# Two-layer trunk: gated delta-rule mixing, attention, and feed-forward blocks

A Trainium2 kernel in Tile, and a series of changes to it. Each change is traced through the code, then its result is given.

The kernel streams 204 weight units from DRAM through three `raw` slots; ScalarE and the Vector engine split each into an F32R high and low part, held in nine `hi`/`lo` slots, and the PE multiplies these with the split activations. The first layer projects keys, queries, values and gates in the order of `ORDER`, applies a short convolution with Silu, and runs a two-chunk delta rule whose triangular blocks are inverted in `blocks` and `doubling`. Work behind each projection is a generator job; `tick` issues ready operations by priority against a modelled clock, and named marks with `wait` fix the order where the code needs one. Large intermediates share the tag `b8` with nine slots, so a tile's first write must find an unused slot or one whose release depends on neither that write nor work held behind it. Semaphores between engines come from the framework's dependency tracking, in the order of issue.

## The inputs

The reference program's inputs, by name, type and shape:

~~~text
x: float32 [1, 256, 1024]
a_w_in: float32 [1, 1024, 4112]
a_conv: float32 [1, 4, 3072]
a_a_log: float32 [1, 8]
a_dt_bias: float32 [1, 8]
a_norm_g: float32 [1, 128]
a_w_out: float32 [1, 1024, 1024]
b_w_qkv: float32 [1, 1024, 3072]
b_w_out: float32 [1, 1024, 1024]
c_w_in: float32 [0, 1024, 6144]
c_gn_g: float32 [0, 2048]
c_w_out: float32 [0, 2048, 1024]
f_w13: float32 [2, 1024, 5632]
f_w2: float32 [2, 2816, 1024]
ln1_g: float32 [2, 1024]
ln1_b: float32 [2, 1024]
ln2_g: float32 [2, 1024]
ln2_b: float32 [2, 1024]
~~~

## The kernel

This version passes the check below. Parts that the changes do not touch are left out, as marked.

~~~python
import heapq
import math
from collections import deque
from contextlib import ExitStack
import numpy as np
import concourse.bass as bass
import concourse.tile as tile
from concourse import mybir
from concourse._compat import with_exitstack
F32 = mybir.dt.float32
F32R = mybir.dt.float32r
AF = mybir.ActivationFunctionType
OP = mybir.AluOpType
AX = mybir.AxisListType
P = 128
D = 1024
SEQ = 256
NT = SEQ // P
KT = D // P
H = 8
HC = 2 * H
DFF = 2816
NFF = DFF // P
ALPHA = 4.0 ** 0.25
SCALE = 128.0 ** -0.5
NEG = -1e30
UCOLS = 1024
NB8 = 9
NT2 = 6
NRAW = 3
NHL = 9
NUNIT = 204
NWARM = 8
NSMALL = 56
LAT = 0.13
SLACK_PE = 0.0
DELTA = 0.1
EPS = 0.0
GET_PRIO = (-3.5, 3), (2.5, 4.3), (17.5, 8.6), (19.0, 3.6), (33.5, 8.9)
LOAD_PRIO = 9.85
LOAD_LAG = 0.0
PR = dict(gates=0, decay=6.4, blocks=0, doubling=6.0, core=0, out0=0, z=2.8, k=1.1, q=5.7, v=2.3, late=5.0, ln=0, ffn=5.6, att=4.4)
POLL = "poll"
ORDER = "k0 k1 k2 k3 q0 v0 q1 q2 q3 v1 z0 v2 v3 z1"
PARTS = (0, 512), (512, 768), (768, 1024)
class Job:
    def __init__(self, gen=None, prio=0.0, t0=0.0):
        self.gen, self.prio, self.t0 = gen, prio, t0
        self.ops, self.end = deque(), {}
    def ready(self, eng, dep=True):
        t = self.t0
        for e, (cross, same) in self.end.items():
            if e == eng:
                t = max(t, same)
            elif dep:
                t = max(t, cross)
        return t
    def last(self):
        return max([self.t0] + [c for c, _ in self.end.values()])
class Clock:
    def __init__(self):
        self.t = dict(pe=0.0, act=0.0, dve=0.0, pool=0.0, sp=0.0, dma=0.0)
        self.main = self.cur = Job()
        self.main_pe = 0.0
        self.table = None
    def issue(self, j, eng, cost, fn, after=0.0, small=False, dep=True, xfer=None, lat=2.2):
        t = self.t
        cost = cost() if callable(cost) else cost
        s = max(t[eng], j.ready(eng, dep), after)
        t[eng] = s + cost
        end = s + cost + LAT + 0.09 * (eng == "pe")
# ... lines 72 to 82 left out
    def now(self):
        return self.t["pe"]
class Slots:
    def __init__(self, tag, n):
        self.tag, self.free = tag, [(0.0, i) for i in range(n)]
        heapq.heapify(self.free)
def width(ap):
    return math.prod(ap.shape[1:])
def _first_use():
    tokens, features, both = 2.73, 2.88, 2.78
    ffn = [(8, tokens)] + ([(1, both)] * 4 + [(1, tokens)] * 2) * 7 + [(1, both)] * 8 + [(8, tokens)]
    f, t = [], 0.0
    for n, step in ([(4, tokens) if s[0] == "z" else (1, features) for s in ORDER.split() for _ in range(1 + (s[0] != "z"))]
                    + [(8, tokens)] + ffn + [(8, tokens)] + [(1, both)] * 16 + [(8, tokens)] + ffn):
        f += [t + step / 2 * k for k in range(n)]
        t += step * n
    return f
@with_exitstack
def trunk_kernel(ctx: ExitStack, tc: tile.TileContext, xT, xtok, wst, wgate, conv, alog, dtb,
                 normg, lnp, rope, out):
    nc = tc.nc
    cst = ctx.enter_context(tc.tile_pool(name="cst", bufs=1))
    wp = ctx.enter_context(tc.tile_pool(name="wp", bufs=1))
    big = ctx.enter_context(tc.tile_pool(name="big", bufs=1))
    wk = ctx.enter_context(tc.tile_pool(name="wk", bufs=2))
    psum = ctx.enter_context(tc.tile_pool(name="psum", bufs=1, space=bass.MemoryType.PSUM))
    dram = ctx.enter_context(tc.tile_pool(name="dram", bufs=1, space=bass.MemoryType.DRAM))
    ctx.enter_context(tc.manual_schedule())
    ck = Clock()
    T = ck.t
    done = {}
    def op(eng, cost, fn, after=0.0, **kw):
        if ck.cur.gen is None:
            return ck.issue(ck.cur, eng, cost, fn, after, **kw)
        ck.cur.ops.append((eng, cost, fn, kw))
    def then(fn):
        if ck.cur.gen is None:
            fn()
        else:
            ck.cur.ops.append((None, 0.0, fn, {}))
    def act(out_, in_, func=AF.Copy, after=0.0, **kw):
        base = 0.09 + 0.00083 * width(out_)
        base += 0.06 * any(not isinstance(kw.get(a, 1.0), float) for a in ("scale", "bias"))
        base += 0.095 * ("accum_out" in kw) + 0.035 * (not isinstance(kw.get("bias", 1.0), float))
        def cost():
            if func in (AF.Exp, AF.Silu) and func != ck.table:
                ck.table = func
                return base + 1.3
            return base
        return op("act", cost, lambda: nc.scalar.activation(out_, in_, func, **kw), after)
    def dve(out_, cost, fn, after=0.0, **kw):
        return op("dve", cost, fn, after, small=width(out_) <= 300, **kw)
    def tt(out_, a, b, alu, after=0.0, rate=1.0):
        return dve(out_, 0.06 + 0.00105 * rate * width(out_), lambda: nc.vector.tensor_tensor(out_, a, b, op=alu), after)
    def stt(out_, a, s, b, op0, op1, **kw):
        dve(out_, 0.12 + 0.00105 * width(out_),
            lambda: nc.vector.scalar_tensor_tensor(out_, a, s, b, op0=op0, op1=op1), **kw)
    def ts(out_, a, s0, s1, op0, op1=None):
        kw = {} if op1 is None else dict(op1=op1)
        dve(out_, 0.08 + 0.0008 * width(out_), lambda: nc.vector.tensor_scalar(out_, a, s0, s1, op0=op0, **kw))
    def vcopy(out_, a):
        dve(out_, 0.06 + 0.0008 * width(out_), lambda: nc.vector.tensor_copy(out_, a))
    def recip(out_, a):
        dve(out_, 0.06 + 0.0065 * width(out_), lambda: nc.vector.reciprocal(out_, a))
    def vsum(out_, a):
        dve(out_, 0.06 + 0.00105 * width(a), lambda: nc.vector.tensor_reduce(out_, a, axis=AX.X, op=OP.add))
    def ptt(out_, a, b, alu):
        cost = max(1.0, 0.17 * width(out_) + 0.55) if alu == OP.pow else 0.15 + 0.0025 * width(out_)
        op("pool", cost, lambda: nc.gpsimd.tensor_tensor(out_, a, b, op=alu))
    def pts(out_, a, s0, s1, op0, op1=None):
        kw = {} if op1 is None else dict(op1=op1)
        op("pool", 0.15 + 0.0025 * width(out_), lambda: nc.gpsimd.tensor_scalar(out_, a, s0, s1, op0=op0, **kw))
    def pstt(out_, a, s, b, op0, op1):
        op("pool", 0.15 + 0.0025 * width(out_),
           lambda: nc.gpsimd.scalar_tensor_tensor(out_, a, s, b, op0=op0, op1=op1))
    def pmemset(out_, v):
        op("pool", 0.05 + 0.00085 * width(out_), lambda: nc.gpsimd.memset(out_, v))
    def select(out_, a, pattern, cmp, fill, mult):
        op("pool", 0.12 + 0.00205 * width(out_),
           lambda: nc.gpsimd.affine_select(out_, a, pattern=pattern, compare_op=cmp, fill=fill, base=0,
                                           channel_multiplier=mult))
    def mm(out_, lhs, rhs, start=True, stop=True, **kw):
        n = width(out_)
        if lhs.dtype == F32R:
            cost = 0.0126 + 0.000419 * n
        elif lhs.shape[0] < P:
            cost = 0.002 * n
        elif lhs.shape[1] <= 32:
            cost = 0.0005 * n
        else:
            cost = 0.008 + 0.00167 * max(n, 128)
        op("pe", cost, lambda: nc.tensor.matmul(out_, lhs, rhs, start=start, stop=stop, **kw))
    def transpose(out_, src):
        op("pe", 0.11, lambda: nc.tensor.transpose(out_, src, ident[:src.shape[0], :src.shape[0]]))
    def transposes(ps, parts):
        for j, src in enumerate(parts):
            transpose(ps[:, j], src)
    def dma(queue, dst, src, xfer=0.1):
        pool = queue is nc.gpsimd
        op("pool" if pool else "sp", 1.05 if pool else 0.1, lambda: queue.dma_start(dst, src), xfer=xfer)
    def split(hi, lo, src, after=0.0):
        tt(lo, src, hi.bitcast(F32), OP.subtract, act(hi, src, after=after))
    class Stream:
        def __init__(self):
            self.raw, self.hi, self.lo = {}, {}, {}
            self.loaded = self.piece = self.freed = 0
            self.late, self.first_at, self.held = [], {}, 0
            self.arrive, self.ready, self.job = {}, {}, Job()
            self.pend = deque()
            self.first_use = _first_use()
            self.freet = {u - NHL: 0.0 for u in range(NHL)}
            self.pieces = [(u, a, b) for u in range(NUNIT)
                           for a, b in (((0, UCOLS // 2), (UCOLS // 2, UCOLS)) if u < NSMALL else ((0, UCOLS),))]
            self.pieces[:4] = self.pieces[1:4:2]
        def load(self):
            i = self.loaded
            self.loaded += 1
            self.raw[i] = wp.tile([P, 2 * UCOLS], F32, tag="raw", name=f"raw{i}", bufs=NRAW)
            t = self.pend.popleft() if self.pend else 0.0
            self.arrive[2 * i] = self.arrive[2 * i + 1] = ck.issue(
                self.job, "sp", 0.1, lambda: nc.sync.dma_start(self.raw[i], wst[i]), t, xfer=2.92, lat=1.1)
        def first(self, s, arrive):
            i, n = (0, 4) if s < 4 else (1, 2)
            if i >= self.loaded:
                self.loaded = i + 1
                self.raw[i] = wp.tile([P, 2 * UCOLS], F32, tag="raw", name=f"raw{i}", bufs=NRAW)
# ... lines 209 to 214 left out
        def lead(self, u):
            return self.first_use[u] - ck.main_pe
        def start(self):
            if self.piece >= len(self.pieces) or len(self.late) > 1:
                return 1e9
            u, a, b = self.pieces[self.piece]
            if u >= self.freed + NHL:
                return 1e9
            if u // 2 >= self.loaded:
                return 1e9
            return max(self.arrive[u] if u > 1 else self.first_at[2 * u + a * 2 // UCOLS], self.freet[u - NHL])
        def start_rest(self):
            return self.late[0][0] if self.late else 1e9
        def prio(self, u):
            lead = self.lead(u)
            return next((p for t, p in GET_PRIO if lead < t), 8.0)
        def head(self):
            u, a, b = self.pieces[self.piece]
            if u not in self.hi:
                self.hi[u] = wp.tile([P, UCOLS], F32R, tag="hi", name=f"hi{u}", bufs=NHL)
                self.lo[u] = wp.tile([P, UCOLS], F32R, tag="lo", name=f"lo{u}", bufs=NHL)
            raw = self.raw[u // 2][:, u % 2 * UCOLS:(u % 2 + 1) * UCOLS]
            cur, ck.cur = ck.cur, self.job
            t = act(self.hi[u][:, a:b], raw[:, a:b], after=self.start())
            ck.cur = cur
            self.late.append((t, u, a, b, raw[:, a:b]))
            self.piece += 1
        def rest(self):
            t, u, a, b, raw = self.late.pop(0)
            cur, ck.cur = ck.cur, self.job
            t = tt(self.lo[u][:, a:b], raw, self.hi[u][:, a:b].bitcast(F32), OP.subtract, t)
            ck.cur = cur
            if b == UCOLS:
                self.ready[u] = t
                if u % 2 and 2 * (self.loaded + len(self.pend)) < NUNIT:
                    self.pend.append(t + LOAD_LAG)
        def get(self, u):
            while u not in self.ready:
                assert u < self.freed + NHL, (u, self.freed)
                if self.late:
                    self.rest()
                elif u // 2 >= self.loaded:
                    self.load()
                else:
                    self.head()
            ck.main.t0 = max(ck.main.t0, self.ready[u])
            return self.hi[u], self.lo[u]
        def free(self, n=1):
            for _ in range(n):
                del self.hi[self.freed], self.lo[self.freed]
                self.freet[self.freed] = ck.now + LAT
                self.freed += 1
    ws = Stream()
    jobs = []
    def spawn(gen, prio=3.0):
        then(lambda cur=ck.cur: jobs.append(Job(gen, prio, max(cur.last(), ck.now if cur is ck.main else 0.0))))
    def advance(j, polled):
        while True:
# ... lines 273 to 285 left out
                def barrier(r=r):
                    j.t0 = j.last() + (r or 0.0)
                    j.end = {}
                if j.gen:
                    j.ops.append((None, 0.0, barrier, {}))
            while j.ops and j.ops[0][0] is None:
# ... lines 292 to 296 left out
                ck.cur = cur
                if j not in jobs:
                    return
            if j.ops:
                return
    def tick():
        polled = set()
        while True:
            for j in list(jobs):
                if j not in polled and (not j.ops or j.ops[0][0] is None):
                    advance(j, polled)
            best = None
            for eng in ("pe", "act", "dve", "pool", "sp"):
                if eng != "pe" and T[eng] > ck.now + DELTA:
                    continue
                lim = ck.now + SLACK_PE if eng == "pe" else max(T[eng], ck.now) + EPS
                cand = [(j.prio, j.ready(eng, j.ops[0][3].get("dep", True)), n, j) for n, j in enumerate(jobs)
                        if j.ops and j.ops[0][0] == eng]
                if eng == "act":
                    if ws.piece < len(ws.pieces):
                        cand.append((ws.prio(ws.pieces[ws.piece][0]), ws.start(), -1, ws.head))
                elif eng == "dve" and ws.late:
                    cand.append((ws.prio(ws.late[0][1]), ws.start_rest(), -1, ws.rest))
                elif eng == "sp" and ws.pend and not ws.held:
                    cand.append((LOAD_PRIO, ws.pend[0], -1, ws.load))
                cand = [c for c in cand if c[1] <= lim]
                if cand:
                    best = min(cand, key=lambda c: c[:3])[3]
                    break
            if best is None:
                return
            if isinstance(best, Job):
                eng, cost, fn, kw = best.ops.popleft()
                ck.issue(best, eng, cost, fn, **kw)
            else:
                best()
    def mark(*names):
        def fn(j=ck.cur):
            for n in names:
                done[n] = j.last()
        then(fn)
    def wait(*names):
        while not all(n in done for n in names):
            yield POLL
        ck.cur.t0 = max([ck.cur.t0] + [done[n] for n in names])
    def idle(ready, what):
        n = 0
        while not ready():
            T["pe"] += 0.1
            tick()
            n += 1
            assert n < 2000, (what, ck.now, [(j.gen, j.ops) for j in jobs])
    def until(*names):
        idle(lambda: all(n in done and done[n] <= ck.now + 0.05 for n in names), names)
        ck.main.t0 = max([ck.main.t0] + [done[n] for n in names])
    slots = {"A": Slots("A", 4), "P": Slots("P", 4), "t2": Slots("t2", NT2), "at": Slots("at", 4)}
    owner = {}
    def take(tag, name):
        t, i = heapq.heappop(slots[tag].free)
        owner[name] = tag, i
        ck.cur.t0 = max(ck.cur.t0, t)
        return f"{tag}_{i}"
    def has(tag, keep=0):
        f = slots[tag].free
        return len(f) > keep and f[0][0] <= ck.now + 0.2
    def rel(*names):
        def fn(j=ck.cur):
            for name in names:
                tag, i = owner.pop(name)
                heapq.heappush(slots[tag].free, (j.last(), i))
        then(fn)
    def bank(tag, name):
        while not has(tag):
            yield POLL
        return psum.tile([P, 512], F32, tag=take(tag, name), name=name, bufs=1)
    def quad(tag, name):
        return (yield from bank(tag, name)).rearrange("p (a b) -> p a b", a=4)
    def main_bank(tag, name):
        idle(lambda: has(tag), name)
        return psum.tile([P, 512], F32, tag=take(tag, name), name=name, bufs=1)
    def t2(name, shape=(P, 512), keep=0):
        while not has("t2", keep):
            yield POLL
        return wk.tile(list(shape), F32, tag=take("t2", name), name=name, bufs=1)
    def b8(name, shape, dtype=F32):
        return big.tile(shape, dtype, tag="b8", name=name, bufs=NB8)
    ui = [0]
    def proj_w(ps):
        hi, lo = (c.rearrange("p (k c) -> p k c", c=P) for c in ws.get(ui[0]))
        for k in range(KT):
            for n, (a, b) in enumerate(((hi, xTh), (hi, xTl), (lo, xTh))):
                mm(ps, a[:, k], b[:, k], start=(k == n == 0), stop=(k == KT - 1 and n == 2))
            tick()
        ws.free()
        ui[0] += 1
    def proj_2(ps):
        hi, lo = (c.rearrange("p (k c) -> p k c", c=P) for c in ws.get(ui[0]))
        both, one = ps.rearrange("p a b -> p (a b)"), ps[:, 0]
        for k in range(KT):
            mm(both, hi[:, k], xT2[:, k].rearrange("p a b -> p (a b)"), start=(k == 0), stop=False)
            tick()
        for k in range(KT):
            mm(one, lo[:, k], xTh[:, k], start=False, stop=(k == KT - 1))
            tick()
        ws.free()
        ui[0] += 1
    def half_bank(name):
        return main_bank("P", name).rearrange("p (a b) -> p a b", a=2)
    def half_sum(s, ps, pname):
        act(s, ps[:, 1])
        yield
        tt(s, s, ps[:, 0], OP.add)
        rel(pname)
        yield
    def proj_x(ps, u, t):
        tk = slice(t * P, (t + 1) * P)
        n = 0
        for j in range(4):
# ... lines 415 to 420 left out
            if t == 1:
                ws.free()
    def acc_out(acc, ot, unit, t, first, last, cols=None):
        tk = slice(t * P, (t + 1) * P)
        hi, lo = unit
        oh, ol = ot
        for n, a, b in cols or ((0, 0, 512), (1, 0, 512)):
            c = slice(n * 512 + a, n * 512 + b)
            for i, (x, w) in enumerate(((oh, hi), (ol, hi), (oh, lo))):
                mm(acc[t][n][:, a:b], x[:, tk], w[:, c], start=first and i == 0, stop=last and i == 2)
                tick()
    lnt = {}
    halves = [slice(0, 512), slice(512, 1024)]
    def ln_tiles(t, row):
        if row not in lnt:
            lnt[row] = load_gb(row), b8(f"y{row}", [P, 2, D])
        return lnt[row][0], lnt[row][1][:, t]
    def residual(t, hres, row, c):
        return lnt[row if hres is None else hres][1][:, t, c]
    def layer_norm(t, acc, names, hres, row, last=False):
        gb, y = ln_tiles(t, row)
        mv = wk.tile([P, 24], F32, tag="lnmv", name=f"lnmv{row}{t}", bufs=2)
        st = wk.tile([P, 4], F32, tag="lnst", name=f"lnst{row}{t}", bufs=2)
# ... lines 444 to 476 left out
    def ln_finish(t, row, n, y):
# ... lines 478 to 488 left out
        if n:
            yield from wait(("xn", row, t, 0), ("xn", row, t, 1))
            mark(("x", row, t))
    def finish_acc(acc, names, t, row, slabs, hres, last=False):
        spawn(layer_norm(t, acc, names, hres, row, last), PR["ln"])
        parts = PARTS if last and t == 1 else ((0, 512), (512, 1024))
# ... lines 495 to 503 left out
    def load_gb(row):
        gb = b8(f"gb{row}", [P, 2, D])
        dma(nc.sync, gb.rearrange("p a b -> p (a b)"),
            bass.AP(tensor=lnp.tensor, offset=lnp.offset + 2 * row * D, ap=[[0, P], [1, 2 * D]]), 2.92)
        return gb
    def new_acc(name, t):
        names = [f"{name}{t}{n}" for n in range(2)]
        return [main_bank("A", n) for n in names], names
    ones = cst.tile([P, P], F32, name="ones")
    nc.gpsimd.memset(ones, 1.0)
    pw = psum.tile([P, 512], F32, tag="A_3", name="pwarm", bufs=1)
    def warm(n):
        for _ in range(n):
            nc.tensor.matmul(pw[:, :P], ones, ones, start=True, stop=True)
    warm(NWARM)
    xraw = b8("xraw", [P, KT, SEQ])
    wg = cst.tile([P, KT, 32], F32, name="wg")
    xt = [4.1, 4.1, 5.1, 5.1, 6.5, 6.5, 7.5, 7.5]
    al = cst.tile([P, 2, H], F32, name="al")
    ea = cst.tile([P, H], F32, name="ea")
# ... lines 524 to 532 left out
    nc.gpsimd.dma_start(al[:, 0], bass.AP(tensor=alog.tensor, offset=alog.offset, ap=[[0, P], [1, H]]))
    nc.gpsimd.dma_start(al[:, 1], bass.AP(tensor=dtb.tensor, offset=dtb.offset, ap=[[0, P], [1, H]]))
    cw = cst.tile([P, 24, 4], F32, name="cw")
    nc.sync.dma_start(cw, conv)
    ws.load()
    ng = cst.tile([P, 1], F32, name="ng")
    nc.sync.dma_start(ng, normg)
    rp = cst.tile([64, 2, SEQ], F32, name="rp")
    nc.sync.dma_start(rp, rope)
    T.update(act=4.1, pe=0.0)
    ident = cst.tile([P, P], F32, name="ident")
    nc.gpsimd.affine_select(ident, ones, pattern=[[-1, P]], compare_op=OP.is_equal, fill=0.0, base=0,
                            channel_multiplier=1)
    sum4 = cst.tile([P, 16], F32, name="sum4")
    nc.gpsimd.memset(sum4, 0.0)
    for c in range(0, P, 32):
        nc.gpsimd.affine_select(sum4, sum4, pattern=[[-1, 16]], compare_op=OP.not_equal, fill=1.0, base=-c,
                                channel_multiplier=1)
    upper = cst.tile([P, P], F32, name="upper")
    nc.gpsimd.affine_select(upper, ones, pattern=[[1, P]], compare_op=OP.is_ge, fill=0.0, base=0,
                            channel_multiplier=-1)
    phalf = cst.tile([P, HC], F32, name="phalf")
    nc.gpsimd.memset(phalf, 0.5)
    nhalf = cst.tile([P, HC], F32, name="nhalf")
    nc.gpsimd.memset(nhalf, -0.5)
    T["pool"] = 5.0
    cmask = cst.tile([P, 2 * P], F32, name="cmask")
    xT2 = big.tile([P, KT, 2, SEQ], F32R, tag="xT2", name="xT2", bufs=1)
    xTh, xTl = xT2[:, :, 0], xT2[:, :, 1]
    beta = cst.tile([P, H, 2], F32, name="beta")
    e2 = cst.tile([P, H, 2], F32, name="e2")
    e2f = e2.rearrange("p h c -> p (h c)")
    eg = cst.tile([P, H], F32, name="eg")
    bB = cst.tile([P, 16], F32, name="bB")
    big_t = {}
    misc = b8("misc", [P, 16, P])
    kd0 = misc[:, 0:8]
    gB, xBT = (misc[:, i:i + 2].rearrange("p a b -> p (a b)").rearrange("p (a b) -> p a b", a=16) for i in (8, 10))
    xB = gB
    gT = cst.tile([P, 16, 16], F32, name="gT")
    tB = misc[:, 12:16].rearrange("p a b -> p (a b)")
    def gates(pg):
# ... lines 575 to 578 left out
        pg2 = yield from bank("A", "pgate2")
        for c in range(2):
            mm(pg2[:, 16 * c:16 * c + 16], gsb[:, c * P:(c + 1) * P], sum4)
        yield
        ba = cst.tile([P, 2, H, 2], F32, name="ba")
        vcopy(ba, pg2[:, :32].rearrange("p (c s h) -> p s h c", c=2, s=2))
        rel("pgate2")
        gt = cst.tile([P, 6, H, 2], F32, name="gt")
        xa, at, s2, acc = gt[:, 1], gt[:, 2], gt[:, 3], gt[:, 4]
        ptt(xa, ba[:, 1], al[:, 1, :, None].to_broadcast([P, H, 2]), OP.add)
        yield
        act(at, xa, AF.Abs)
        act(at, at, AF.Exp, scale=-1.0)
        act(gt[:, 0], ba[:, 0], AF.Exp, scale=-1.0)
        act(ea, al[:, 0], AF.Exp)
        nea = cst.tile([P, H], F32, name="nea")
        pts(nea, ea, -1.0, None, OP.mult)
        yield
        pts(s2, at, 2.0, None, OP.add)
        pts(gt[:, 0], gt[:, 0], 1.0, None, OP.add)
        yield
        recip(s2, s2)
        recip(beta, gt[:, 0])
        yield
        ptt(at, at, s2, OP.mult)
        ptt(s2, at, at, OP.mult)
        pts(acc, s2, 1.0 / 15, 1.0 / 13, OP.mult, OP.add)
        for m in (11, 9, 7, 5, 3, 1):
            ptt(acc, acc, s2, OP.mult)
            pts(acc, acc, 1.0 / m, None, OP.add)
        ptt(acc, acc, at, OP.mult)
        pts(xa, xa, 0.0, None, OP.max)
        pts(acc, acc, 2.0, None, OP.mult)
        ptt(acc, acc, xa, OP.add)
        gg = cst.tile([P, H, 2], F32, name="gg")
        ptt(gg, acc, nea[:, :, None].to_broadcast([P, H, 2]), OP.mult)
        yield
        ggf = gg.rearrange("p h c -> p (h c)")
        pc = yield from bank("A", "pcum")
        mm(pc[0:16, 128:256], ggf, upper)
        mm(pc[:, 0:16], upper, ggf)
        mm(pc[:, 16:32], ones, ggf)
        transpose(pc[0:16, 256:384], beta.rearrange("p h c -> p (h c)"))
        yield
        gT = cst.tile([16, P], F32, name="gT")
        vcopy(gT, pc[0:16, 128:256])
        d1 = dram.tile([16, P], F32, name="d1")
        d2 = dram.tile([HC, P], F32, name="d2")
        grow = big_t["grow"] = b8("grow", [P, HC, P])
        dT = big_t["dT"] = b8("dT", [P, HC, P])
        dma(nc.sync, d1, gT)
        then(lambda: setattr(ws, "held", 4))
        bT = cst.tile([16, P], F32, name="bT")
        vcopy(bT, pc[0:16, 256:384])
        ngc = cst.tile([P, 16], F32, name="ngc")
        ts(ngc, pc[:, 0:16], -1.0, None, OP.mult)
        tt(e2f, pc[:, 16:32], ngc, OP.add)
        rel("pcum")
        for j in range(4):
            spawn(decay(j, d1, ngc), PR["decay"])
        act(e2, e2, AF.Exp)
        act(eg, ngc.rearrange("p (h c) -> p h c", c=2)[:, :, 1], AF.Exp, scale=-1.0)
# ... lines 641 to 651 left out
        pmemset(xBT.rearrange("p a b -> p (a b)")[:, 0:256:17], 1.0)
        mark("gates")
        pmemset(cmask, 0.0)
        select(cmask[:, P:], cmask[:, P:], [[-1, P]], OP.is_ge, NEG, 1)
        yield from wait(*[("decay", j) for j in range(4)])
        g1 = grow.rearrange("p (h c) t -> p h c t", c=2)[:, :, 1]
        act(g1, g1, AF.Exp)
        mark("decay")
        yield
    def decay(j, d1, ngc):
        grow, dT = big_t["grow"], big_t["dT"]
        c = slice(4 * j, 4 * j + 4)
        dma(nc.sync, grow[:, c].rearrange("p a b -> p (a b)"),
            bass.AP(tensor=d1.tensor, offset=d1.offset + 512 * j, ap=[[0, P], [1, 512]]), 0.95)
        then(lambda: setattr(ws, "held", ws.held - 1))
        yield
        select(dT[:, c], grow[:, c], [[0, 4], [1, P]], OP.is_ge, NEG, -1)
        for i in range(c.start, c.stop):
            act(dT[:, i], dT[:, i], AF.Exp, bias=ngc[:, i:i + 1])
        mark(("decay", j))
    def conv_silu(dst, ps, pname, ft0, name):
        y = yield from t2(f"cy{name}", (P, 2, SEQ))
        for f in range(2):
            act(y[:, f], ps[:, f], AF.Copy, scale=cw[:, ft0 + f, 3:4])
        yield
        for s in (1, 2, 3):
            for f in range(2):
                w = cw[:, ft0 + f]
                stt(y[:, f, s:], ps[:, f, :SEQ - s], w[:, 3 - s:4 - s], y[:, f, s:], OP.mult, OP.add)
            if s == 3:
                rel(pname)
            yield
        then(lambda j=ck.cur: setattr(j, "prio", j.prio + PR["late"]))
        yield from wait("decay")
        act(dst, y, AF.Silu)
        rel(f"cy{name}")
        yield
    def to_tokens(src, name):
        ps = yield from quad("A", name)
        transposes(ps, [src[:, i // 2, (i % 2) * P:(i % 2 + 1) * P] for i in range(4)])
        return ps
    def sumsq(ps, ss, j, name):
        for i in range(4):
            sq = wk.tile([P, P], F32, tag="sq", name=f"sq{name}{i}")
            act(sq, ps[:, i], AF.Square, accum_out=ss[:, 4 * j + i:4 * j + i + 1])
    z_first = ORDER.index("z0") < ORDER.index("v0")
    kT = b8("kT", [P, H, SEQ])
    ssk = cst.tile([P, HC], F32, name="ssk")
    ssq = cst.tile([P, HC], F32, name="ssq")
    nk = cst.tile([P, HC], F32, name="nk")
    eq = cst.tile([P, HC], F32, name="eq")
    l21 = cst.tile([P, 16, 16], F32, name="l21")
    dG, dX, dXT = (dram.tile([HC, 4, 32, 32], F32, name=n) for n in ("dG", "dX", "dXT"))
    def place(d, r, c, w=16):
        return bass.AP(tensor=d.tensor, offset=d.offset + 32 * r + c, ap=[[1024, 64], [32, 16], [1, w]])
    def keys(j, ps, pname):
        yield from conv_silu(kT[:, 2 * j:2 * j + 2], ps, pname, 8 + 2 * j, f"k{j}")
        mark(("kT", j))
        if j == 0:
            big_t["gdT"] = b8("gdT", [P, HC, P])
        pg = yield from quad("A", f"gram{j}")
        for i in range(4):
            kc = kT[:, 2 * j + i // 2, (i % 2) * P:(i % 2 + 1) * P]
            mm(pg[:, i], kc, kc)
        yield
        gdT = big_t["gdT"]
        tt(gdT[:, 4 * j:4 * j + 4], pg, big_t["dT"][:, 4 * j:4 * j + 4], OP.mult)
        rel(f"gram{j}")
        mark(("gd", j))
        if j == 3:
            spawn(blocks(), PR["blocks"])
        pt = yield from to_tokens(kT[:, 2 * j:2 * j + 2], f"ptk{j}")
        yield
        sumsq(pt, ssk, j, f"k{j}")
        for i in range(2):
            act(kd0[:, 2 * j + i], pt[:, 2 * i], scale=e2f[:, 4 * j + 2 * i:4 * j + 2 * i + 1])
        rel(f"ptk{j}")
        mark(("ssk", j))
        if j == 3:
            yield from wait(*[("ssk", i) for i in range(4)])
            ts(nk, ssk, 1e-6, None, OP.add)
            yield
            ptt(nk, nk, phalf, OP.pow)
            mark("nk")
    def load_l21():
        yield from wait("gates")
        for h in range(2):
            dma(nc.sync, l21[64 * h:64 * h + 64], place(dG, 0, 16), 0.4)
        mark("l21")
        yield
    def out_diag(out32):
        out32(nc.sync, dX, (0, 16), (0, 16), xB)
        out32(nc.sync, dXT, (0, 16), (0, 16), xBT)
        mark("diag")
        yield
    def blocks():
        gdT = big_t["gdT"]
        yield from wait("gates", *[("gd", j) for j in range(4)])
        for b in range(4):
            r = slice(32 * b, 32 * b + 32)
            dma(nc.sync, dG[:, b].rearrange("a j i -> j a i"), gdT[r, :, r], 0.25)
        yield
        for q in range(2):
            dma(nc.sync, gB[64 * q:64 * q + 64], place(dG, 16 * q, 16 * q), 0.4)
        spawn(load_l21(), PR["blocks"])
        yield
        for n in "XV":
            big_t[n] = b8(n, [P, HC, P])
            pmemset(big_t[n], 0.0)
        cB = cst.tile([P, 2, 16], F32, name="cB")
        mB = ones[:, :64].rearrange("p (a b) -> p a b", a=8)
# ... lines 763 to 768 left out
        def sub(t, r, c, n, ap):
            a = t[:, r, c:c + 1]
            return bass.AP(tensor=a.tensor, offset=a.offset, ap=[list(a.ap[0])] + ap)
# ... lines 772 to 784 left out
        def out32(q, d, r, c, src):
            for h in range(2):
                t = src[64 * h:64 * h + 64]
                dma(q, bass.AP(tensor=d.tensor, offset=d.offset + 32 * r[h] + c[h],
                               ap=[[1024, 64], [32, t.shape[1]], [1, t.shape[2]]]), t, 0.65)
# ... lines 790 to 800 left out
        yield
        yield from wait("l21")
        act(gT, l21.rearrange("p a b -> p b a"))
        yield
# ... lines 805 to 818 left out
        yield
        yield from wait("diag")
        Xc = big_t["Xc"] = tB.rearrange("p (a b) -> p a b", a=16)
        Vc = big_t["Vc"] = w.rearrange("p (a b) -> p a b", a=16)
# ... lines 823 to 830 left out
    def diagonal(Xc, Vc):
        X, V = big_t["X"], big_t["V"]
        for b in (0, 32):
            act(X[b:b + 32, :, b:b + 32], Xc[b:b + 32])
        for b in (64, 96, 0, 32):
            act(V[b:b + 32, :, b:b + 32], Vc[b:b + 32])
        yield from wait(("lv32", 0), ("lv32", 1))
        rel("wa")
        mark("diagonal")
    def doubling(G):
        gdT, X, V, Xc, Vc = (big_t[n] for n in ("gdT", "X", "V", "Xc", "Vc"))
        c = slice(8 * G, 8 * G + 8)
# ... lines 843 to 865 left out
        yield
        yield from wait("diagonal")
        py = (yield from bank("A", f"py64{G}")).rearrange("p (a b) -> p a b", a=8)
        for i in range(8):
# ... lines 870 to 881 left out
        act(V[:64, 8 * G:8 * G + 4, 64:], pz[:64, :4], scale=-1.0)
        ts(V[:64, 8 * G + 4:8 * G + 8, 64:], pz[:64, 4:], -1.0, None, OP.mult)
        rel(f"pz64{G}")
        mark(("V", 2 * G), ("V", 2 * G + 1))
    def mm4(tag, name, lhs, rhs):
        ps = yield from quad(tag, name)
        for i in range(4):
            mm(ps[:, i], lhs[:, i], rhs[:, i])
        return ps
    def queries(j, ps, pname):
        if j == 0:
            big_t["qT"] = b8("qT", [P, H, SEQ])
            big_t["aT"] = big_t["dT"]
        qT, aT = big_t["qT"], big_t["aT"]
        yield from conv_silu(qT[:, 2 * j:2 * j + 2], ps, pname, 2 * j, f"q{j}")
        pt = yield from to_tokens(qT[:, 2 * j:2 * j + 2], f"ptq{j}")
        yield
        sumsq(pt, ssq, j, f"q{j}")
        rel(f"ptq{j}")
        yield from wait(("gd", j))
        pa = yield from quad("A", f"pa{j}")
        for i in range(4):
            c = slice((i % 2) * P, (i % 2 + 1) * P)
            mm(pa[:, i], kT[:, 2 * j + i // 2, c], qT[:, 2 * j + i // 2, c])
        yield
        tt(aT[:, 4 * j:4 * j + 4], pa, big_t["dT"][:, 4 * j:4 * j + 4], OP.mult)
        rel(f"pa{j}")
        g1 = big_t["grow"].rearrange("p (h c) t -> p h c t", c=2)[:, 2 * j:2 * j + 2, 1]
        q1 = qT[:, 2 * j:2 * j + 2, P:]
        tt(q1, q1, g1, OP.mult)
        mark(("q", j))
        if j == 3:
            yield from wait("nk", *[("q", i) for i in range(4)])
            ts(eq, ssq, 1e-6, 128.0 * 1e-6, OP.add, OP.mult)
            mark("q")
    def values(j, ps, pname):
        vt = yield from t2(f"vt{j}", (P, 2, SEQ))
        yield from conv_silu(vt, ps, pname, 16 + 2 * j, f"v{j}")
        yield from wait("nk", *["q"] * z_first)
        pt = yield from to_tokens(vt, f"ptv{j}")
        rel(f"vt{j}")
        yield
        if "nv" not in big_t:
            big_t["nv"] = b8("nv", [P, HC, P])
        for i in range(4):
            act(big_t["nv"][:, 4 * j + i], pt[:, i], scale=nk[:, 4 * j + i:4 * j + i + 1])
        rel(f"ptv{j}")
        mark(("nv", j))
    ms = cst.tile([P, 3, 2, H], F32, name="ms")
    eqv = eq.rearrange("p (h c) -> p c h", c=2)
    oT = {}
    def core(G):
        hs = slice(4 * G, 4 * G + 4)
        yield from wait(("nv", 2 * G), ("nv", 2 * G + 1), ("V", 2 * G), ("V", 2 * G + 1))
        Vv, Av, nvv = (t.rearrange("p (h c) t -> p c h t", c=2) for t in (big_t["V"], big_t["aT"], big_t["nv"]))
        k1, q1 = kT[:, hs, P:], big_t["qT"][:, hs, P:]
        def sb(name, pname, ps, **kw):
            yield
            t = yield from t2(f"{name}{G}", (P, 4, P))
            act(t, ps, **kw)
            rel(pname)
            return t
        def fin(c, pname, ps):
            for i in range(4):
                sq = wk.tile([P, P], F32, tag="sq", name=f"so{G}{c}{i}")
                act(sq, ps[:, i], AF.Square, accum_out=ms[:, 0, c, 4 * G + i:4 * G + i + 1])
            yield
            stt(ms[:, 1, c, hs], ms[:, 0, c, hs], 1.0 / 128, eqv[:, c, hs], OP.mult, OP.add)
            yield
            ptt(ms[:, 2, c, hs], ms[:, 1, c, hs], nhalf[:, :4], OP.pow)
            yield
            yield from wait(("z", G, c))
            zz = big_t["zz"]
            for i in range(4):
                h = 4 * G + i
                z = zz[:, c, h * P:(h + 1) * P]
                stt(z, ps[:, i], ms[:, 2, c, h:h + 1], z, OP.mult, OP.mult)
            rel(pname)
            spawn(gate_out(G, c), PR["core"])
        def out0(u0):
            po0 = yield from mm4("A", f"po0{G}", Av[:, 0, hs], u0)
            rel(f"u0{G}")
            yield from fin(0, f"po0{G}", po0)
# ... lines 965 to 969 left out
        yield
        spawn(out0(u0), PR["out0"])
        s1 = yield from sb("s1", f"ps1{G}", ps1)
        yield
        pk = yield from mm4("A", f"pk{G}", k1, s1)
        yield
        r1 = yield from t2(f"r1{G}", (P, 4, P))
        for i in range(4):
            stt(r1[:, i], pk[:, i], eg[:, 4 * G + i:4 * G + i + 1], nvv[:, 1, 4 * G + i], OP.mult, OP.subtract)
        rel(f"pk{G}")
        yield
# ... lines 981 to 985 left out
        po = yield from quad("A", f"po1{G}")
        for i in range(4):
            mm(po[:, i], q1[:, i], s1[:, i], start=True, stop=False)
            mm(po[:, i], Av[:, 1, 4 * G + i], u1[:, i], start=False, stop=True)
        rel(f"s1{G}", f"u1{G}")
        mark(("core", G))
        yield
        yield from fin(1, f"po1{G}", po)
    def gates_z(G, t, pz):
        yield from wait("decay", *["q"] * (not z_first))
        if "zz" not in big_t:
            big_t["zz"] = b8("zz", [P, 2, D])
        act(big_t["zz"][:, t, 512 * G:512 * G + 512], pz, AF.Silu)
        rel(f"pz{G}{t}")
        mark(("z", G, t))
    def gate_out(G, t):
        yield from wait(*[("V", j) for j in range(4)])
        if "oTh" not in oT:
            oT["oTh"] = b8("oTh", [P, KT, SEQ], F32R)
            oT["oTl"] = b8("oTl", [P, KT, SEQ], F32R)
        zz = big_t["zz"]
        yield
        po = yield from quad("P", f"poT{G}{t}")
        transposes(po, [zz[:, t, (4 * G + i) * P:(4 * G + i + 1) * P] for i in range(4)])
        yield
        tk = slice(t * P, (t + 1) * P)
        oh = oT["oTh"][:, 4 * G:4 * G + 4, tk]
        act(oh, po, scale=ng[:, 0:1])
        yield
        stt(oT["oTl"][:, 4 * G:4 * G + 4, tk], po, ng[:, 0:1], oh.bitcast(F32), OP.mult, OP.subtract)
        rel(f"poT{G}{t}")
        mark(*[("wo", t, 4 * G + i) for i in range(4)])
    def load_res():
        yield from wait(("core", 0), ("core", 1))
        y = b8("y0", [P, 2, D])
        dma(nc.sync, y, xtok, 2.92)
        lnt[0] = load_gb(0), y
        yield
        mark("res")
# ... lines 1025 to 1039 left out
    def made(name):
        at[name] = T["dve"] + LAT - 0.48
    def x_part(n):
        c = slice(2 * n, 2 * n + 2)
        split(xTh[:, c], xTl[:, c], xraw[:, c], xt[2 * n])
        made(("x", n))
    def w_part(u):
        ws.head()
        ws.rest()
        made(("w", u))
# ... lines 1050 to 1087 left out
    def out_proj_norm(ot, hres, row, order, name):
# ... lines 1089 to 1108 left out
        ui[0] += KT
    def ffn(li, hres, row, last=False):
        hts = {}
        def ht(f):
            if f // 4 not in hts:
                hts[f // 4] = b8(f"ht{li}_{f}", [P, 2, 4, SEQ], F32R)
            t = hts[f // 4]
            return t[:, 0, f % 4], t[:, 1, f % 4]
# ... lines 1117 to 1158 left out
        def ff(f):
            ps = []
            for j in range(2):
                ps.append(half_bank(f"pf{li}{f}{j}"))
                proj_2(ps[j])
            spawn(act_mul(f, ps), PR["ffn"])
# ... lines 1165 to 1195 left out
    def keep_v(t, G, pv):
        act(vv[:, t, 512 * G:512 * G + 512], pv)
        rel(f"pv{t}{G}")
        mark(("vv", t, G))
        yield
# ... lines 1201 to 1209 left out
    def attention(h, ps):
        while not has("at"):
            yield POLL
        w = big.tile([P, 4, 512], F32, tag="b8", name=f"at{h}", bufs=NB8)
# ... lines 1214 to 1231 left out
        mx = wk.tile([P, 8], F32, tag="mx", name=f"mx{h}", bufs=4)
# ... lines 1233 to 1273 left out
def _units(w):
    k, n = w.shape[0] // P, w.shape[1] // P
    return list(w.reshape(k, P, n, P).transpose(2, 1, 0, 3).reshape(n, P, k * P))
def _units_x(w):
    return list(w.reshape(4, 2, P, 512).transpose(0, 2, 1, 3).reshape(4, P, 2 * 512))
def _weights(i):
# ... lines 1280 to 1285 left out
    u += list(i["a_w_out"][0].reshape(KT, P, D))
    def ffn(l):
        w13, w2 = i["f_w13"][l], i["f_w2"][l].reshape(NFF, P, D)
        g, v = _units(w13[:, :DFF]), _units(w13[:, DFF:])
        c = _units_x(w13[:, :512]) + _units_x(w13[:, DFF:DFF + 512])
        for p in range(9):
            c += [g[4 + 2 * p], v[4 + 2 * p], g[5 + 2 * p], v[5 + 2 * p]]
            if p < 7:
                c += [w2[2 * p], w2[2 * p + 1]]
        return c + list(w2[14:])
# ... lines 1296 to 1304 left out
def _rope():
    half = 16
    inv = np.power(np.float32(500000.0), -np.arange(half, dtype=np.float32) / np.float32(half)).astype(np.float32)
    ang = np.arange(SEQ, dtype=np.float32)[None, :] * inv[:, None]
    c, s = np.cos(ang).astype(np.float32), np.sin(ang).astype(np.float32)
    one, zero = np.ones_like(c), np.zeros_like(c)
    return np.ascontiguousarray(np.stack([np.concatenate([c, one, c, one]), np.concatenate([-s, zero, s, zero])], 1))
def kernel(**inputs):
# ... lines 1313 to 1331 left out
    args = [nc.dram_tensor(k, v.shape, F32, kind="ExternalInput").ap() for k, v in arrays.items()]
    out = nc.dram_tensor("out_0_dram", (SEQ, D), F32, kind="ExternalOutput").ap()
# ... lines 1334 to 1338 left out
~~~

## The check

Each version is built for the chip and then run in the instruction-level simulator with its race detector on. The run must end, and the outputs must be finite and agree with the reference within bounds. A version can fail by a data race (a PSUM bank conflict among them), a semaphore race, a deadlock, NaN or inf, wrong values, a read of memory that it has not written, or a refusal by the build. The simulator fills memory that was never written with NaN and refuses most reads of bytes that still belong to an earlier tile. Tile gives a tile its slot at its first write; tiles of one tag take their slots in the order in which the code first writes them, while other ready work may be reordered; a deadlock over slots is found when the kernel is built.

## Change 1, to the kernel above

~~~diff
--- before.py
+++ after.py
@@ -31,17 +31,17 @@
 NHL = 9
 NUNIT = 204
 NWARM = 8
-NSMALL = 56
+NSMALL = 40
 LAT = 0.13
 SLACK_PE = 0.0
 DELTA = 0.1
 EPS = 0.0
-GET_PRIO = (-3.5, 3), (2.5, 4.3), (17.5, 8.6), (19.0, 3.6), (33.5, 8.9)
-LOAD_PRIO = 9.85
+GET_PRIO = (3.5, 3.3), (4.5, 0), (12.5, 5.9), (17.0, 3.6), (18.0, 11.7)
+LOAD_PRIO = 6.35
 LOAD_LAG = 0.0
-PR = dict(gates=0, decay=6.4, blocks=0, doubling=6.0, core=0, out0=0, z=2.8, k=1.1, q=5.7, v=2.3, late=5.0, ln=0, ffn=5.6, att=4.4)
+PR = dict(gates=2.5, decay=5.2, blocks=0, doubling=1, mask=3, core=2.5, out0=3.2, z=1, k=2.6, q=4.0, v=1.4, late=3.0, ln=0, ffn=5.6, att=4.4)
 POLL = "poll"
-ORDER = "k0 k1 k2 k3 q0 v0 q1 q2 q3 v1 z0 v2 v3 z1"
+ORDER = "k0 k1 k2 k3 q0 q1 q2 q3 z0 v0 v1 v2 v3 z1"
 PARTS = (0, 512), (512, 768), (768, 1024)
 class Job:
     def __init__(self, gen=None, prio=0.0, t0=0.0):
@@ -718,6 +718,7 @@
         tt(gdT[:, 4 * j:4 * j + 4], pg, big_t["dT"][:, 4 * j:4 * j + 4], OP.mult)
         rel(f"gram{j}")
         mark(("gd", j))
+        spawn(causal(j), PR["mask"])
         if j == 3:
             spawn(blocks(), PR["blocks"])
         pt = yield from to_tokens(kT[:, 2 * j:2 * j + 2], f"ptk{j}")
@@ -733,6 +734,11 @@
             yield
             ptt(nk, nk, phalf, OP.pow)
             mark("nk")
+    def causal(j):
+        yield from wait(("gd", j), "gates")
+        dT = big_t["dT"][:, 4 * j:4 * j + 4]
+        select(dT, dT, [[0, 4], [1, P]], OP.is_ge, 0.0, -1)
+        mark(("causal", j))
     def load_l21():
         yield from wait("gates")
         for h in range(2):
@@ -898,7 +904,7 @@
         yield
         sumsq(pt, ssq, j, f"q{j}")
         rel(f"ptq{j}")
-        yield from wait(("gd", j))
+        yield from wait(("gd", j), ("causal", j))
         pa = yield from quad("A", f"pa{j}")
         for i in range(4):
             c = slice((i % 2) * P, (i % 2 + 1) * P)
~~~

The change retunes priorities and NSMALL, moves the q and z0 projections ahead of v0 in ORDER, and adds a causal(j) job that masks dT in place before queries uses it. Two things are to be checked: whether zz, nv and the other b8 tiles are first written in an order whose slots come free, and whether causal(j) writes dT only between the gdT product and the aT product.

With z0 ahead of v0, `z_first` is true: `gates_z` waits for "decay", and `values` waits for "nk" and "q" before `b8("nv", ...)`. The printed `b8` calls up to there name xraw, misc, kT, grow, dT, gdT, X, V, qT, zz and nv: eleven tiles, NB8 = 9. `proj_w` and `proj_2` read xT2, which `x_part` fills from xraw, so xraw's slot returns early and ten tiles fit. "q" is marked behind all four `tt(q1, q1, g1, OP.mult)`, the last printed reads of grow. The eleventh first write is nv's or a later one, so grow's slot is freed by work already issued. oTh and oTl follow all four V marks, which `doubling` sets behind its reads of gdT and X; y0 and gb0 follow both core marks, behind the printed reads of kT and qT.

`keys` issues the gdT product, marks ("gd", j), then spawns `causal(j)`, which waits for that mark. `queries` waits for ("causal", j) before its `tt` into aT. All three touch columns 4j to 4j+3 of one tile, so tracking keeps them in issue order. The select repeats `decay`'s test t ≥ p and puts 0.0 where exp(-1e30) already gave 0. "gates" is marked before `gates` waits for `decay`, so no circle forms.

Verdict: it passes the check.

Result: the version passed the check.

## Change 2, on top of change 1

~~~diff
--- before.py
+++ after.py
@@ -665,9 +665,8 @@
             bass.AP(tensor=d1.tensor, offset=d1.offset + 512 * j, ap=[[0, P], [1, 512]]), 0.95)
         then(lambda: setattr(ws, "held", ws.held - 1))
         yield
-        select(dT[:, c], grow[:, c], [[0, 4], [1, P]], OP.is_ge, NEG, -1)
         for i in range(c.start, c.stop):
-            act(dT[:, i], dT[:, i], AF.Exp, bias=ngc[:, i:i + 1])
+            act(dT[:, i], grow[:, i], AF.Exp, bias=ngc[:, i:i + 1])
         mark(("decay", j))
     def conv_silu(dst, ps, pname, ft0, name):
         y = yield from t2(f"cy{name}", (P, 2, SEQ))
@@ -904,7 +903,7 @@
         yield
         sumsq(pt, ssq, j, f"q{j}")
         rel(f"ptq{j}")
-        yield from wait(("gd", j), ("causal", j))
+        yield from wait(("gd", j))
         pa = yield from quad("A", f"pa{j}")
         for i in range(4):
             c = slice((i % 2) * P, (i % 2 + 1) * P)
~~~

The change drops the select in decay, so Exp reads grow directly into dT, and queries no longer waits for causal(j). Two things are to be checked: whether every reader of gdT gets right, finite values when dT is unmasked at the gdT product, and whether aT, which shares dT's bytes, is masked by causal(j) before core reads it.

`grow` holds the cumulated gates g_t on every partition and `ngc` holds −g_p, so `act(dT[:, i], grow[:, i], AF.Exp, bias=ngc[:, i:i + 1])` computes exp(g_t − g_p) for every t and p. `gg` is minus `ea` times a softplus, so g falls along the chunk. For t < p the exponent is a sum of p − t positive steps, up to 127 of them. Fp32 overflows above about 88.7, a mean step of 0.7, and nothing printed bounds a step: `ea` is the Exp of an input. The select that put NEG there is gone, and `decay` has no clamp. The Exp itself therefore writes inf into the corner of dT where p is far above t. `keys` would carry it into gdT, and `blocks` copies whole 32×32 diagonal squares, both triangles.

`causal(j)` still replaces t < p by 0.0, which masks aT whether it stands before or after the `tt`. `core` opens with a wait on nv and V marks that does not name it, a second weakness. That one comes later: `keys` passes `wait("decay")` only after the Exps, and `causal(j)` follows ("gd", j). The non-finite values exist before either.

Verdict: it produces NaN or inf.

Result: the version produced NaN or inf.

~~~text
NonfiniteError: dt.float32@grow_347_set+1536:[[2048, 128], [1, 128]]_acted has 1268 nonfinite elements, 7.7392578125%
~~~

## Change 3, on top of change 1

~~~diff
--- before.py
+++ after.py
@@ -39,7 +39,7 @@
 GET_PRIO = (3.5, 3.3), (4.5, 0), (12.5, 5.9), (17.0, 3.6), (18.0, 11.7)
 LOAD_PRIO = 6.35
 LOAD_LAG = 0.0
-PR = dict(gates=2.5, decay=5.2, blocks=0, doubling=1, mask=3, core=2.5, out0=3.2, z=1, k=2.6, q=4.0, v=1.4, late=3.0, ln=0, ffn=5.6, att=4.4)
+PR = dict(gates=2.5, decay=5.2, blocks=0, doubling=1, core=2.5, out0=3.2, z=1, k=2.6, q=4.0, v=1.4, late=3.0, ln=0, ffn=5.6, att=4.4)
 POLL = "poll"
 ORDER = "k0 k1 k2 k3 q0 q1 q2 q3 z0 v0 v1 v2 v3 z1"
 PARTS = (0, 512), (512, 768), (768, 1024)
@@ -718,7 +718,6 @@
         tt(gdT[:, 4 * j:4 * j + 4], pg, big_t["dT"][:, 4 * j:4 * j + 4], OP.mult)
         rel(f"gram{j}")
         mark(("gd", j))
-        spawn(causal(j), PR["mask"])
         if j == 3:
             spawn(blocks(), PR["blocks"])
         pt = yield from to_tokens(kT[:, 2 * j:2 * j + 2], f"ptk{j}")
@@ -734,11 +733,6 @@
             yield
             ptt(nk, nk, phalf, OP.pow)
             mark("nk")
-    def causal(j):
-        yield from wait(("gd", j), "gates")
-        dT = big_t["dT"][:, 4 * j:4 * j + 4]
-        select(dT, dT, [[0, 4], [1, P]], OP.is_ge, 0.0, -1)
-        mark(("causal", j))
     def load_l21():
         yield from wait("gates")
         for h in range(2):
@@ -904,7 +898,7 @@
         yield
         sumsq(pt, ssq, j, f"q{j}")
         rel(f"ptq{j}")
-        yield from wait(("gd", j), ("causal", j))
+        yield from wait(("gd", j))
         pa = yield from quad("A", f"pa{j}")
         for i in range(4):
             c = slice((i % 2) * P, (i % 2 + 1) * P)
~~~

The change removes the causal job, its spawn, its priority and the wait on it in queries, keeping the retuned constants and ORDER. Two things are to be checked: whether the select with NEG in decay alone leaves dT zero wherever aT must be zero, and whether queries overwrites dT through aT only after the gdT product has read the same columns.

`decay` runs `select(dT[:, c], grow[:, c], [[0, 4], [1, P]], OP.is_ge, NEG, -1)`, which keeps grow where t − p ≥ 0 and writes -1e30 elsewhere. The Exp with a finite `ngc` bias turns -1e30 into 0. So dT is zero for t < p, and the finite `pa` times it gives a zero in aT. The removed select had the same pattern, comparison and multiplier with fill 0.0, so it wrote zeros over zeros.

`keys` issues `tt(gdT[:, 4 * j:4 * j + 4], ...)` and then marks ("gd", j). `queries` waits for that mark before its `tt` into `aT[:, 4 * j:4 * j + 4]`, the same four columns. The write is issued behind the read on the Vector engine, and tracking keeps the write behind the read.

No remaining wait names ("causal", j), and only the removed spawn used `PR["mask"]`. `causal` made no tile: eleven `b8` tiles still share nine slots, xraw's returns after `x_part`, and nv, waiting for "q", is issued behind grow's last reads in `queries`.

Verdict: it passes the check.

Result: the version passed the check.

## Change 4, to the kernel above

~~~diff
--- before.py
+++ after.py
@@ -555,7 +555,7 @@
     nc.gpsimd.memset(phalf, 0.5)
     nhalf = cst.tile([P, HC], F32, name="nhalf")
     nc.gpsimd.memset(nhalf, -0.5)
-    T["pool"] = 5.0
+    T["pool"] = 3.0
     cmask = cst.tile([P, 2 * P], F32, name="cmask")
     xT2 = big.tile([P, KT, 2, SEQ], F32R, tag="xT2", name="xT2", bufs=1)
     xTh, xTl = xT2[:, :, 0], xT2[:, :, 1]
@@ -585,33 +585,28 @@
         rel("pgate2")
         gt = cst.tile([P, 6, H, 2], F32, name="gt")
         xa, at, s2, acc = gt[:, 1], gt[:, 2], gt[:, 3], gt[:, 4]
-        ptt(xa, ba[:, 1], al[:, 1, :, None].to_broadcast([P, H, 2]), OP.add)
+        tt(xa, ba[:, 1], al[:, 1, :, None].to_broadcast([P, H, 2]), OP.add)
         yield
         act(at, xa, AF.Abs)
         act(at, at, AF.Exp, scale=-1.0)
         act(gt[:, 0], ba[:, 0], AF.Exp, scale=-1.0)
         act(ea, al[:, 0], AF.Exp)
-        nea = cst.tile([P, H], F32, name="nea")
-        pts(nea, ea, -1.0, None, OP.mult)
-        yield
-        pts(s2, at, 2.0, None, OP.add)
-        pts(gt[:, 0], gt[:, 0], 1.0, None, OP.add)
-        yield
+        yield
+        ts(s2, at, 2.0, None, OP.add)
+        ts(gt[:, 0], gt[:, 0], 1.0, None, OP.add)
         recip(s2, s2)
         recip(beta, gt[:, 0])
-        yield
-        ptt(at, at, s2, OP.mult)
-        ptt(s2, at, at, OP.mult)
-        pts(acc, s2, 1.0 / 15, 1.0 / 13, OP.mult, OP.add)
-        for m in (11, 9, 7, 5, 3, 1):
-            ptt(acc, acc, s2, OP.mult)
-            pts(acc, acc, 1.0 / m, None, OP.add)
-        ptt(acc, acc, at, OP.mult)
-        pts(xa, xa, 0.0, None, OP.max)
-        pts(acc, acc, 2.0, None, OP.mult)
-        ptt(acc, acc, xa, OP.add)
+        tt(at, at, s2, OP.mult)
+        ts(xa, xa, 0.0, None, OP.max)
+        tt(s2, at, at, OP.mult)
+        tt(xa, xa, ea[:, :, None].to_broadcast([P, H, 2]), OP.mult)
+        ts(acc, s2, 1.0 / 15, None, OP.mult)
+        tt(at, at, ea[:, :, None].to_broadcast([P, H, 2]), OP.mult)
+        for m in (13, 11, 9, 7, 5, 3):
+            stt(acc, acc, 1.0 / m, s2, OP.add, OP.mult)
+        stt(acc, acc, 1.0, at, OP.add, OP.mult)
         gg = cst.tile([P, H, 2], F32, name="gg")
-        ptt(gg, acc, nea[:, :, None].to_broadcast([P, H, 2]), OP.mult)
+        stt(gg, acc, -2.0, xa, OP.mult, OP.subtract)
         yield
         ggf = gg.rearrange("p h c -> p (h c)")
         pc = yield from bank("A", "pcum")
~~~

The change moves the gate arithmetic in gates from GpSimd to the Vector engine, folds ea into at and xa, drops nea and two yields, and sets T["pool"] to 3.0. Two things are to be checked: whether gg still equals minus ea times the softplus, each in-place update following the last read of the old value, and whether b8 tiles' first writes keep an order whose slots come free.

After the Exps, `at` holds u = exp(−|x|). `tt(at, at, s2, OP.mult)` makes z = u/(2+u), `tt(s2, at, at, OP.mult)` reads z for z², and only afterwards is `at` multiplied by `ea`. `xa` is clamped at 0 before it takes `ea`. The start z²/15 and six steps `(acc + 1/m) * s2`, m from 13 to 3, give z²/3 + … + z¹⁴/15; the next `stt` adds 1 and multiplies by `ea`·z. The last forms −2·ea·atanh(z) − ea·max(x, 0), which is minus `ea` times the softplus. `best.ops.popleft()` issues a job's operations in code order, so the missing yields change only modelled times and, through them, the order between jobs; tracking supplies the waits.

`T["pool"]` belongs to the same modelled clock and can shift issue order between jobs. Eleven `b8` tiles, xraw to zz, share nine slots, and xraw's returns after `x_part`. `z_first` is false here, so zz waits for "q", which is marked behind all four `tt(q1, q1, g1, OP.mult)` reads of grow. The eleventh first write is zz's or later, so grow's slot comes free through work already issued. oTh and oTl still wait for all four V marks, set behind `doubling`'s reads of gdT and X.

Verdict: it passes the check.

Result: the version passed the check.

## Change 5, to the kernel above

~~~diff
--- before.py
+++ after.py
@@ -935,6 +935,7 @@
         yield from wait(("nv", 2 * G), ("nv", 2 * G + 1), ("V", 2 * G), ("V", 2 * G + 1))
         Vv, Av, nvv = (t.rearrange("p (h c) t -> p c h t", c=2) for t in (big_t["V"], big_t["aT"], big_t["nv"]))
         k1, q1 = kT[:, hs, P:], big_t["qT"][:, hs, P:]
+        zz = big_t["zz"]
         def sb(name, pname, ps, **kw):
             yield
             t = yield from t2(f"{name}{G}", (P, 4, P))
@@ -951,7 +952,6 @@
             ptt(ms[:, 2, c, hs], ms[:, 1, c, hs], nhalf[:, :4], OP.pow)
             yield
             yield from wait(("z", G, c))
-            zz = big_t["zz"]
             for i in range(4):
                 h = 4 * G + i
                 z = zz[:, c, h * P:(h + 1) * P]
@@ -992,9 +992,9 @@
         yield
         yield from fin(1, f"po1{G}", po)
     def gates_z(G, t, pz):
-        yield from wait("decay", *["q"] * (not z_first))
         if "zz" not in big_t:
             big_t["zz"] = b8("zz", [P, 2, D])
+        yield from wait("decay")
         act(big_t["zz"][:, t, 512 * G:512 * G + 512], pz, AF.Silu)
         rel(f"pz{G}{t}")
         mark(("z", G, t))
~~~

The change binds zz at the start of core, calls zz's b8 in gates_z before the wait, and drops the conditional wait on "q" there. Two things are to be checked: whether big_t["zz"] exists whenever core(G) passes its first wait, and whether zz's first write takes a b8 slot whose release depends on no work issued behind that write.

`gates_z` now enters `big_t["zz"]` at its first step, and `core(G)` looks it up after two nv and two V marks. A lookup reserves nothing; the slot is taken by the first write, the `AF.Silu` into zz. What counts is the wait in front of that write.

Eleven `b8` tiles share nine slots. With xraw's returned, zz needs one of misc, kT, grow, dT, gdT, X, V, qT, nv. `z_first` is false, so the dropped wait was for "q", marked behind grow's last reads in `queries`. Now "decay" suffices. On ACT the lowest number wins: z is 2.8, doubling 6.0, and `queries` stands at 5.7 + 5.0 = 10.7 before its own Silu.

`tc.manual_schedule()` holds ScalarE to the order of issue. zz's Silu waits at its head. grow needs `tt(q1, q1, g1, OP.mult)`, fed by a query Silu behind it. gdT, X and misc's `Xc` need `doubling`, which copies on ACT. V, dT as aT, nv, kT and qT need `core(1)`, hence v2 and v3, projected after z0 and convolved through ACT. The circle closes: deadlock.

Verdict: it deadlocks.

Result: the version deadlocked.

~~~text
DeadlockException: Deadlock detected!
Tile zz_1242 (needed by I-1243, InstActivation from kernel.py::132) is waiting for a slot of tag 'b8' of pool 'big' (bufs=9); all of that tag's slots are held by V_915, X_914, dT_348, gdT_717, grow_347, kT_143, misc_141, nv_986, qT_612.
Tile raw15_1312 (needed by I-1313, InstDMACopy from kernel.py::203) is waiting for a slot of tag 'raw' of pool 'wp' (bufs=3); all of that tag's slots are held by raw12_1037, raw13_1096, raw14_1231.
If the tiles on a line above must be live at the same time, raise bufs= for their tag or give some of them another tag.
  line 1334, in kernel: with tile.TileContext(nc) as tc:
~~~
